# A change to a kernel

A Trainium2 kernel in raw Bass. Each change is traced through the code before it is run; then its result is given, and at the end why.

## The inputs

From the reference program:

~~~python
D_MODEL = 1024
BATCH = 1
SEQ = 256
DEPTH = 1
MIX_WIDTH = D_MODEL
MLA_WIDTH = MIX_WIDTH // 2
RET_WIDTH = MIX_WIDTH - MLA_WIDTH
MLA_HEADS = 4
MLA_NOPE_DIM = 128
MLA_ROPE_DIM = 64
MLA_QK_DIM = MLA_NOPE_DIM + MLA_ROPE_DIM
MLA_V_DIM = MLA_WIDTH // MLA_HEADS
MLA_Q_RANK = 256
MLA_KV_RANK = 128
Q_BLOCK = 128
RET_HEADS = 4
RET_HEAD_DIM = RET_WIDTH // RET_HEADS
RET_CHUNK = 128
MEM_TOKENS = 256
CROSS_HEADS = 4
CROSS_HEAD_DIM = D_MODEL // CROSS_HEADS
N_GROUPS = 4
EXPERTS_PER_GROUP = 8
N_EXPERTS = N_GROUPS * EXPERTS_PER_GROUP
TOP_K = 2
EXPERT_FF = 256
ROPE_BASE = 10000.0
EPS = 1e-6
NEG_INF = -1e30
IN_SPLITS = (MLA_Q_RANK, MLA_KV_RANK, MLA_ROPE_DIM, RET_WIDTH, RET_WIDTH, RET_WIDTH, RET_WIDTH)
IN_COLS = sum(IN_SPLITS)
D_RNN = D_MODEL
RG_HEADS = 4
RG_BLOCK = D_RNN // RG_HEADS
RG_C = 8.0
CONV4_WIDTH = 4
D_CONV = D_MODEL
CONV3_WIDTH = 3
D_FF = ((8 * D_MODEL + 3 * 256 - 1) // (3 * 256)) * 256
PLE_DIM = 256
W_IN = sum(IN_SPLITS_2)
def setup_inputs(seed=0):
    out = dict(first_inputs(seed))
    for name, value in second_inputs(seed + 1).items():
        if name != "x":
            out[name + "_2"] = value
    return out
def setup_inputs(seed=0):
    import zlib
    import numpy as np
    out = dict(_drawn_inputs(seed))
    spreads = {}
    factors = {'mla_q_norm_g': 7.698,
     'mla_kv_norm_g': 8.0,
     'mla_q_qk_g': 8.0,
     'mla_k_qk_g': 8.0,
     'ret_gn_g': 12.741,
     'cross_norm_g': 8.0,
     'mem_norm_g': 4.609,
     'cross_q_qk_g': 4.7,
     'cross_k_qk_g': 5.085,
     'b_rg_r_2': 200.0,
     'b_rg_i_2': 200.0,
     'g_ple_2': 200.0,
     'moe_norm_g': 8.0,
     'router_b_group': 8.0,
     'router_b_expert': 8.0,
     'g_mix_2': 8.0,
     'conv4_b_2': 64.0,
     'w_rg_r_2': 64.0,
     'w_rg_i_2': 38.0,
     'lru_lambda_2': 50.064,
     'g_ffn_2': 47.667,
     'p_2': 8.0,
     'conv4_w_2': 8.0,
     'w_ple_gate_2': 8.0,
     'w_ple_2': 8.0}
    for name, (base, spread) in spreads.items():
        noise = np.random.default_rng([zlib.crc32(name.encode()), seed]).standard_normal(out[name].shape)
        drawn = base * np.exp(spread * noise) if base else spread * noise
        out[name] = __import__('jax').numpy.asarray(drawn.astype(out[name].dtype))
    for name, factor in factors.items():
        out[name] = (out[name] * factor).astype(out[name].dtype)
    return out
~~~

## The kernel

This version passes the check below. Parts that the changes do not touch are left out, as marked.

~~~python
from contextlib import ExitStack
import numpy as np
import concourse.bass as bass
from concourse import mybir
F32 = mybir.dt.float32
F32R = mybir.dt.float32r
I32 = mybir.dt.int32
ALU = mybir.AluOpType
ACT = mybir.ActivationFunctionType
AX = mybir.AxisListType.X
P = 128
D = 1024
T = 2
KD = D // P
EPS = 1e-6
SLOT = 2048
RING = 3
HEADS = 4
NOPE, ROPE, QK = 128, 64, 192
CROSS = 256
GROUPS, PER_GROUP = 4, 8
EXPERTS = GROUPS * PER_GROUP
# ... lines 23 to 25 left out
STRIP = 32
QUAD = P // STRIP
QUADS = EXPERTS // QUAD
QUAD_UNITS = 3 * QUAD
# ... lines 30 to 32 left out
RET = 128
NEG = -1e30
VEC_ROWS = (4 + 3 + 4) * KD
def constants():
    ident = np.eye(P, dtype=np.float32)
    i = np.arange(P)
    mask = np.zeros((P, 2 * P), np.float32)
    mask[:, P:] = np.where(i[None, :] <= i[:, None], 0.0, NEG)
    j, q = np.arange(P)[:, None], np.arange(2 * P)[None, :]
    decay = []
    for h in range(HEADS):
        g = np.log(1.0 - 2.0 ** (-5.0 - h))
        decay.append(np.where(q >= j, np.exp((q - j) * g), 0.0) * RET ** -0.5)
    decay = np.stack(decay, 1).reshape(P, -1)
    inv = [np.float32(10000.0) ** (-np.arange(n, dtype=np.float32) / np.float32(n)) for n in (ROPE // 2, RET // 2)]
# ... lines 48 to 59 stand in the diff
        unit = 2.0 ** (np.floor(np.log2(left)) - 7)
        parts.append(float(np.floor(left / unit) * unit))
        left -= parts[-1]
    return parts + [float(np.float32(left))]
def build(nc, a, out):
    with ExitStack() as ctx:
        program(nc, a, out, ctx)
def program(nc, a, out, ctx):
    def sb(name, shape, dt=F32):
        return ctx.enter_context(nc.sbuf_tensor(name, shape, dt))
    sems = {}
    def sem(name):
        if name not in sems:
            sems[name] = ctx.enter_context(nc.semaphore(name))
        return sems[name]
    bank = [ctx.enter_context(nc.psum_tensor(f"bank{b}", [P, 512], F32)) for b in range(8)]
    def parts(*tensors):
        memory = ExitStack()
        made = [memory.enter_context(nc.sbuf_tensor(name, shape, dt)) for name, shape, dt in tensors]
        return memory, made
    stage = sb("stage", [P, RING, SLOT])
    split_memory, (w_hi, w_lo) = parts(("w_hi", [P, RING, SLOT], F32R), ("w_lo", [P, RING, SLOT], F32R))
    split_memory.close()
    whole = sb("whole", [P, 2 * RING, SLOT])
    x = sb("x", [P, T, D])
    zeros, ones, before_it = (sb(n, [P, P], F32R) for n in ("zeros", "ones", "before_it"))
    xs = sb("xs", [P, T, D])
    turned_memory, (xT_hi, xT_lo, aT_hi, aT_lo, cT_hi, cT_lo) = parts(
        ("xT_hi", [P, KD, 2 * P], F32R), ("xT_lo", [P, KD, 2 * P], F32R), ("aT_hi", [P, 2, 2 * P], F32R),
        ("aT_lo", [P, 2, 2 * P], F32R), ("cT_hi", [P, 3, 2 * P], F32R), ("cT_lo", [P, 3, 2 * P], F32R))
    turned_memory.close()
    return_memory, (rows_unit,) = parts(("rows_unit", [P, SLOT], F32))
    return_memory.close()
    y_hi, y_lo = sb("y_hi", [P, 2, 512], F32R), sb("y_lo", [P, 2, 512], F32R)
    xg = sb("xg", [P, KD, P])
    slot_of = sb("slot_of", [P, T, P])
    token_now = sb("token_now", [P, T, P], F32R)
    hiddenT = sb("hiddenT", [P, 2, P])
# ... lines 98 to 112 stand in the diff
    def gain_of(gain, k):
        return ret_g[:, k - HEADS:k - HEADS + 1] if gain == RET_G else norm_g[:, gain, k:k + 1]
    gather_g = sb("gather_g", [P, KD])
    qn_g = sb("qn_g", [P, 2])
    kvn_g = sb("kvn_g", [P, 1])
    nope_g = sb("nope_g", [P, 2])
    rope_g = sb("rope_g", [P, 2, ROPE])
    cqk_g = sb("cqk_g", [P, 2, 2])
    r_bias = sb("r_bias", [P, CHOICES])
# ... lines 122 to 129 stand in the diff
    conv4_b, half_br, half_bi, lam = (vec[:, (7 + n) * KD:(8 + n) * KD] for n in range(4))
    softplus2 = sb("softplus2", [P, KD])
    sums, inverse, rstd, half_rstd = (sb(n, [P, T]) for n in ("sums", "inverse", "rstd", "half_rstd"))
    ffn_scale = sb("ffn_scale", [P, T])
    result_sums = sb("result_sums", [P, T, 2])
# ... lines 135 to 150 left out
    def over_both(v):
        return v.unsqueeze(1).to_broadcast([P, 2, 256])
# ... lines 153 to 193 left out
    attention_memory.close()
    embed = sb("embed", [P, T, D])
# ... lines 196 to 208 left out
    recurrent_memory.close()
# ... lines 210 to 212 left out
    over_values, over_scores = (eb(n, [P, SLOT])[:] for n in ("over_values", "over_scores"))
    raw_turned = eb("raw_turned", [P, KD, T * P])
    over_latent = [eb(f"over_latent{n}", [P, SLOT])[:] for n in range(2)]
    logits, biased, diffs, exps = (eb(n, [P, T, FIELDS * PER_GROUP]) for n in ("logits", "biased", "diffs", "exps"))
# ... lines 217 to 220 left out
    slot_gates = eb("slot_gates", [P, QUADS, 2])
# ... lines 222 to 225 left out
    over_queries, over_turned = (eb(n, [P, SLOT])[:] for n in ("over_queries", "over_turned"))
    over_hT = over_queries.rearrange("p (a k n) -> p a k n", a=4, k=2)[:, 0]
    expert_memory.close()
# ... lines 229 to 237 left out
    before = []
# ... lines 239 to 250 left out
    U_OUT = len(before)
    U_CQ, U_CO = U_OUT + 4, U_OUT + 8
# ... lines 253 to 276 left out
    def count(u0, per=0, i=0):
# ... lines 278 to 280 left out
    class Stream:
        def __init__(self, places, pairs):
            self.places, self.pairs, self.halved = places, pairs, (0, 1)
# ... lines 284 to 287 left out
        def slot(self, u):
            return stage[:, self.places[u]]
        def uses(self, u, pairs_only=False):
            return sum(self.places[v] == self.places[u] and (not pairs_only or v in self.pairs or v in self.halved) for v in range(u + 1))
        def landings(self, u, per, i, pairs_only=False):
            n = 16 * self.uses(u, pairs_only)
            return i * (16 * self.uses(u + per, pairs_only) - n) + n if per and u + per < len(self.places) else n
        def last_in_slot(self, u):
            return max((v for v in range(u) if self.places[v] == self.places[u]), default=None)
# ... lines 297 to 301 left out
    def load_unit(sp, src, cols, u0, st=main):
        slot_free(sp, st, u0)
        s = st.places[u0]
# ... lines 305 to 308 left out
    def load_both(sp, gate, up, u0, st=main):
        slot_free(sp, st, u0)
        s = st.places[u0]
        half = SLOT // 2
        for dst, src, landed in ((st.slot(u0)[:, 0:half], gate, st.landed), (st.slot(u0)[:, half:SLOT], up, st.up_landed)):
# ... lines 314 to 324 left out
    def split_hi(act, cols, u0, per=0, i=0, st=main):
        s, src = u0 % RING, st.slot(u0)
        act.wait_ge(st.landed[st.places[u0]], st.landings(u0, per, i))
        if u0 >= RING:
            act.wait_ge(st.unit_done, count(u0 - RING + 1, per, i))
        if u0 in st.pairs:
            nc.scalar.activation(beside(w_hi, s, 0), of_both(st, u0, 0), ACT.Copy).then_inc(st.half_ready, 1)
            act.wait_ge(st.up_landed[st.places[u0]], st.landings(u0, per, i, pairs_only=True))
# ... lines 333 to 337 left out
    def split_lo(dve, cols, u0, per=0, i=0, st=main):
# ... lines 339 to 352 left out
    def half_hi(act, u0, n, st=main):
        s, half = u0 % RING, cols_of(u0) // 2
        if n == 0:
            act.wait_ge(st.landed[st.places[u0]], st.landings(u0, 0, 0))
# ... lines 357 to 381 left out
        quarter_hi_ready(dve, u0, q)
        nc.vector.tensor_tensor(w_lo[at], stage[at], w_hi[at].bitcast(F32), ALU.subtract)\
            .then_inc(main.lo_ready if q == 3 else sem("first_lo"), 1)
    HI, LO = [whole[:, s] for s in range(RING)], [whole[:, RING + s] for s in range(RING)]
# ... lines 386 to 392 stand in the diff
    def kind_of(i):
        return i % QUAD_UNITS // QUAD
    def expert_unit(i):
        return rows_unit[:] if i == ROWS_UNIT else places[(i - (i > ROWS_UNIT)) % LAPS]
    def before_in_place(i):
        n = i - (i > ROWS_UNIT) - LAPS
        return n + (n >= ROWS_UNIT)
    def units_here(eng, q, kind):
        eng.wait_ge(units_landed[kind][q % 2], 16 * QUAD * (q // 2 + 1))
    UNITS_DONE = ("gates_done", "ups_done", "downs_done")
    def unit_read(eng, i):
        eng.wait_ge(sem(UNITS_DONE[kind_of(i)]), (2 if kind_of(i) == 2 else 1) * QUAD * (i // QUAD_UNITS + 1))
    def strip(j):
        return slice(STRIP * j, STRIP * j + STRIP)
    products = (["mem_gain"] + [f"mem{n}" for n in range(4)] + [f"kc{n}" for n in range(4)] + ["vec", "gains"]
# ... lines 408 to 412 left out
                + [("qc0", 6), ("qc1", 7), ("qc2", 4), ("qc3", 5), ("cp00", 6), ("cp01", 7),
                   ("co00", 4), ("co01", 5), ("cp10", 6), ("cp11", 7)]
                + [("catc0", 4), ("catc1", 5), ("catc2", 6), ("catc3", 7), ("pT", 6), ("moe0", 4), ("moe1", 5), ("moe2", 6), ("router0", 7), ("router1", 4), ("moe3", 5), ("moe4", 6), ("rank", 7)]
# ... lines 416 to 430 left out
    def product(eng, name):
        b, g = where[name]
        eng.wait_ge(filled[b - 4], g + 1)
        return bank[b]
    def frees(ins, name):
        ins.then_inc(freed[where[name][0] - 4], 1)
    def been_read(eng, name):
        b, g = where[name]
        eng.wait_ge(freed[b - 4], g + 1)
    def row(v):
# ... lines 441 to 447 stand in the diff
    small_loads += [
        (vec_in[0:4 * KD], a["conv4_w_2"][0].rearrange("w (k p) -> (w k) p", p=P)),
        (vec_in[4 * KD:7 * KD], a["conv3_w_2"][0].rearrange("w (k p) -> (w k) p", p=P)),
        (vec_in[7 * KD:8 * KD], a["conv4_b_2"][0].rearrange("(k p) -> k p", p=P)),
        (vec_in[8 * KD:9 * KD], a["b_rg_r_2"][0].rearrange("h (k p) -> (h k) p", p=P)),
        (vec_in[9 * KD:10 * KD], a["b_rg_i_2"][0].rearrange("h (k p) -> (h k) p", p=P)),
        (vec_in[10 * KD:11 * KD], a["lru_lambda_2"][0].rearrange("(k p) -> k p", p=P)),
# ... lines 455 to 457 left out
        (r_bias[:, EXPERTS:], a["router_b_group"].to_broadcast([P, GROUPS])),
        (r_bias[:, 0:EXPERTS], a["router_b_expert"].to_broadcast([P, EXPERTS])),
# ... lines 460 to 462 left out
    for n, g in enumerate(("mla_q_qk_g", "mla_k_qk_g")):
        small_loads.append((nope_g[:, n:n + 1], a[g][0, 0:NOPE].rearrange("(p k) -> p k", k=1)))
        small_loads.append((rope_g[:, n], a[g][:, NOPE:QK].to_broadcast([P, ROPE])))
    for n, g in enumerate(("cross_q_qk_g", "cross_k_qk_g")):
        for k in range(2):
            small_loads.append((cqk_g[:, n, k:k + 1], a[g][0, P * k:P * k + P].rearrange("(p k) -> p k", k=1)))
    for t in range(T):
        small_loads.append((pos_i[:, t:t + 1], a["positions"][0, P * t:P * t + P].rearrange("(p k) -> p k", k=1)))
# ... lines 471 to 498 left out
    def copy_half(eng, name, j, dst, scale):
        b = product(eng, name)
# ... lines 501 to 506 left out
    def by_slots(v):
        return v.rearrange("p t (e s) -> p t e s", e=QUAD)
# ... lines 509 to 511 left out
    def routing(dve, then):
        tt, ts, stt = nc.vector.tensor_tensor, nc.vector.tensor_scalar, nc.vector.scalar_tensor_tensor
        flat = route[:].rearrange("p a n -> p (a n)")
        rows, cells = T * FIELDS, T * FIELDS * PER_GROUP
# ... lines 516 to 519 left out
        def by_row(v):
            return v.rearrange("p (r e) -> p r e", e=PER_GROUP)
        def by_group(v):
            return v.rearrange("p (t g e) -> p t g e", t=T, e=PER_GROUP)
# ... lines 524 to 527 left out
        def across(v):
            return v.unsqueeze(2).to_broadcast([P, rows, PER_GROUP])
# ... lines 530 to 535 left out
        my_group = group_hot.unsqueeze(3).to_broadcast([P, T, GROUPS, PER_GROUP])
        marks = by_group(chosen[:])
        row_weight = first_weight.unsqueeze(1).to_broadcast([P, rows, PER_GROUP])
        def largest(dst, src):
            return nc.vector.tensor_reduce(dst, src, AX, ALU.max)
        def choose():
            score = flat_of(biased)
            for t in range(T):
                ins = stt(biased[:, t, 0:CHOICES], product(dve, f"router{t}")[:, 0:CHOICES], rstd[:, t:t + 1], r_bias[:], ALU.mult, ALU.add)
# ... lines 545 to 553 left out
            tt(experts_of(weights), first_weight.unsqueeze(1).unsqueeze(1).to_broadcast([P, T, GROUPS, PER_GROUP]), my_group, ALU.mult)
# ... lines 555 to 561 left out
            then(tt(rows_of, rows_of, by_token(best_mine).to_broadcast([P, T, EXPERTS]), ALU.is_equal))
            tt(marks, experts_of(equal), experts_of(hot1_mine), ALU.add).then_inc(sem("experts_chosen"), 1)
        def differences():
            for t in range(T):
                been_read(dve, f"router{t}")
            then(largest(best_logit, by_row(flat_of(logits))))
            tt(by_row(flat_of(diffs)), by_row(flat_of(logits)), across(best_logit), ALU.subtract).then_inc(sem("route_diffs"), 1)
        def number_slots():
            dve.wait_ge(sem("experts_chosen"), 1)
            b = product(dve, "rank")
            then(stt(flat_of(hot_rank), b[:, 0:T * EXPERTS], 1.0, chosen[:].bitcast(F32), ALU.add, ALU.mult))
        def keep_counts():
# ... lines 574 to 580 stand in the diff
            dve.wait_ge(sem("norm_half"), nth(NORMS, "moe"))
            then(tt(gate_scale[:], half_rstd[:], rstd[:], ALU.mult))
        def weigh():
            dve.wait_ge(sem("route_exps"), 1)
            ge, ee = exps[:, :, EXPERTS:CHOICES], exps[:, :, 0:EXPERTS]
# ... lines 586 to 596 left out
            nc.vector.tensor_copy(token_gates[:, :, :, 1], half_rstd[:].unsqueeze(2).to_broadcast([P, T, EXPERTS])).then_inc(sem("token_gates"), 1)
            tt(token_gates[:, :, :, 0], chosen_exps, by_token(group_sum).to_broadcast([P, T, EXPERTS]), ALU.mult).then_inc(sem("token_gates"), 1)
        def count_overflow():
            been_read(dve, "rank")
            then(ts(counts[:], counts[:], STRIP + 0.5, None, ALU.is_gt))
# ... lines 602 to 605 left out
    def store(eng, t, at):
        eng.dma_start(out[0].rearrange("(t p) d -> p t d", p=P)[:, t, at], embed[:, t, at]).then_inc(sem("stored"), 16)
    block = ctx.enter_context(nc.Block())
    @block.sync
    def _(sp):
# ... lines 611 to 619 left out
        def load_expert(sp, i):
            q, kind = i // QUAD_UNITS, kind_of(i)
            src = experts_w[kind][QUAD * q + i % QUAD]
            sp.dma_start(expert_unit(i), src).then_inc(units_landed[kind][q % 2], 16)
        def load_last_downs(c, landed):
            for i in range(QUADS * QUAD_UNITS - QUAD, QUADS * QUAD_UNITS):
                unit_read(sp, before_in_place(i))
                src = experts_w[2][i % QUAD + EXPERTS - QUAD]
# ... lines 628 to 633 left out
        load_unit(sp, *before[1], 1)
        load_unit(sp, *before[2], 2)
        sp.dma_start(x[:], a["x"][0].rearrange("(t p) d -> p t d", p=P)).then_inc(sem("x_loaded"), 16)
        for u in range(3, U_MOE):
            load_unit(sp, *before[u], u)
# ... lines 639 to 645 stand in the diff
                load_both(sp, *both_of(e, half), u0, st)
            def step(i):
                n = 3 * i
                both(i + 1, 0, base + n + 2)
                both(i + 1, 1, base + n + 3)
                load_unit(sp, down_of(i), 2048, base + n + 4, st=st)
            both(0, 0, base)
            both(0, 1, base + 1)
# ... lines 654 to 681 stand in the diff
        load_last_downs(0, units_landed[2][1])
        load_last_downs(1, sem("last_halves"))
        w_in2 = a["w_in_2"][0].rearrange("(k p) n -> p k n", k=KD)
        rg = [a[w][0].rearrange("h (k p) n -> h p k n", k=2) for w in ("w_rg_r_2", "w_rg_i_2")]
        def load_head(h, j):
            u, group = U_HEADS + UNITS_HEAD * h + j, HEAD_GROUPS[j]
            if group is None:
                load_unit(sp, rg[j != RG_R][h:h + 1].rearrange("h p k n -> p (h k) n"), 512, u)
# ... lines 690 to 696 stand in the diff
            sp.wait_ge(sem("over_started"), 1)
            with sp.Fori(0, EXPERTS) as e:
                sp.wait_ge(sem("over_started"), e + 1)
                for dst, src in zip((over_latent[0], over_latent[1], over_scores), experts_w):
# ... lines 701 to 718 left out
    def _(pool):
        nc.gpsimd.memset(one_col[:], 1.0).then_inc(sem("ones_set"), 1)
        pool.wait_ge(sem("x_loaded"), 16)
        for dst, src in small_loads:
            pool.dma_start(dst, src).then_inc(sem("constants_loaded"), 16)
        product(pool, "rs2")
# ... lines 725 to 731 left out
        pool.dma_start(fin_g[:], row(a["g_final_2"]).to_broadcast([P, D])).then_inc(sem("last_loaded"), 16)
    @block.scalar
    def _(act):
# ... lines 735 to 763 left out
        def high_parts(name, gain, pairs=range(4)):
            for n in pairs:
                b = product(act, f"{name}{n}")
# ... lines 767 to 783 left out
        def copy_to(dst, name, rows=P, **kw):
            b = product(act, name)
            n = int(np.prod(dst.shape[1:]))
# ... lines 787 to 793 left out
        been_read(act, "mem_gain")
# ... lines 795 to 809 left out
        def tables():
            act.wait_ge(sem("constants_loaded"), 16 * len(small_loads))
            act.wait_ge(sem("angles"), 1)
            nc.scalar.activation(trig[:, 1].rearrange("p t n -> p (t n)"), angle[:, 0], ACT.Sin)
            nc.scalar.activation(angle[:, 1], angle[:, 0], ACT.Abs).then_inc(sem("angles_abs"), 1)
            act.wait_ge(sem("angles"), 2)
            nc.scalar.activation(trig[:, 0].rearrange("p t n -> p (t n)"), angle[:, 2], ACT.Sin).then_inc(sem("trig"), 1)
# ... lines 817 to 827 left out
        for c in range(2):
            if c:
                splits_to(U_LAT + 1)
                been_read(act, "gains")
# ... lines 832 to 910 left out
        def query_positions():
            b = product(act, "qr")[:, :].rearrange("p (n t) -> p n t", n=2)
# ... lines 913 to 959 left out
        splits_to(U_CO + 1)
# ... lines 961 to 982 left out
        half_hi(act, U_CO + 1, 0)
        turned_queries(0)
        half_hi(act, U_CO + 1, 1)
# ... lines 986 to 998 left out
        half_hi(act, U_CO + 2, 0)
        probs(1, 0)
        probs(1, 1)
        half_hi(act, U_CO + 2, 1)
        split[0] = U_CO + 3
        high_parts("catc", None, (0, 1))
        high_parts("catc", None, (2, 3))
        been_read(act, "vec")
# ... lines 1007 to 1009 left out
        splits_to(U_CO + 4)
        warm_up(ACT.Sqrt)
        def turned_high(n, to, cols):
            return nc.scalar.activation(to, product(act, f"moe{n}")[:, 0:cols].rearrange("p (k q) -> p k q", k=to.shape[1]), ACT.Copy)
# ... lines 1014 to 1029 left out
        for t in range(T):
            frees(nc.scalar.activation(logits[:, t, 0:CHOICES], product(act, f"router{t}")[:, 0:CHOICES], ACT.Copy, scale=rstd[:, t:t + 1]),
# ... lines 1032 to 1037 left out
        def swiglu(name, base, steps, scale_of):
# ... lines 1039 to 1045 left out
            def step(i, first=False):
                if not first:
                    split_hi(act, SLOT, base + 4, 3, i - 1)
                split_hi(act, SLOT, base + 2, 3, i)
                tanhs(i)
                split_hi(act, SLOT, base + 3, 3, i)
                high(i)
            step(0, first=True)
            with act.Fori(1, steps - 1) as i:
                step(i)
            split_hi(act, SLOT, base + 1 + 3 * (steps - 1))
            split_hi(act, SLOT, base + 3 * steps - 1)
            tanhs(steps - 1)
            high(steps - 1, cT_hi)
            split_hi(act, SLOT, U_GATE)
        def expert_quad(q):
# ... lines 1062 to 1065 left out
            act.wait_ge(sem("ups_done"), QUAD * (q + 1))
# ... lines 1067 to 1069 left out
            for c in range(2):
                act.wait_ge(sem("downs_done"), QUAD * (2 * q + c + 1))
                nc.scalar.activation(y_hi[:, c], bank[4 + c][:, :], ACT.Copy).then_inc(sem("expert_y_hi"), 1)
        def embed_copies(t):
            for c in range(2):
                act.wait_ge(sem("embed_filled"), 2 * t + c + 1)
                nc.scalar.activation(embed[:, t, 512 * c:512 * c + 512], bank[EMBED_BANKS[c]][:, :], ACT.Copy).then_inc(sem("embed_copied"), 1)
        for q in range(QUADS):
# ... lines 1078 to 1083 left out
        def first_columns_hi(f):
            u, s = U_HEADS, U_HEADS % RING
            if f == 0:
                act.wait_ge(main.landed[s], main.landings(u, 0, 0))
                act.wait_ge(sem("gates_done"), QUAD * QUADS)
# ... lines 1089 to 1093 left out
        with act.If(over_flag > 0):
            with act.Fori(0, EXPERTS) as e:
# ... lines 1096 to 1098 left out
                act.wait_ge(sem("over_turned"), e + 1)
# ... lines 1100 to 1115 left out
        act.wait_ge(sem("ups_done"), QUAD * QUADS)
        split_hi(act, SLOT, U_HEADS + C_CONV)
        with act.Fori(0, HEADS) as h:
# ... lines 1119 to 1130 left out
            nc.scalar.activation(y_sq[:], y_in[:], ACT.Square, scale=float(np.sqrt(0.044715))).then_inc(sem("y_squared"), 1)
# ... lines 1132 to 1134 left out
            nc.scalar.activation(y_tanh[:], y_sq[:], ACT.Tanh, scale=float(np.sqrt(2 / np.pi))).then_inc(sem("gelu_tanh"), 1)
# ... lines 1136 to 1153 left out
            split_hi(act, SLOT, U_HEADS + 9, UNITS_HEAD, h)
# ... lines 1155 to 1158 left out
            split_hi(act, SLOT, U_HEADS + 10, UNITS_HEAD, h)
            act.wait_ge(sem("gates_scaled"), h * 2 + 2)
            nc.scalar.activation(gc_tanh[:], gc_tanh[:], ACT.Tanh, scale=0.5).then_inc(sem("gc_tanh"), 1)
            split_hi(act, SLOT, U_HEADS + 11, UNITS_HEAD, h)
# ... lines 1163 to 1207 left out
        last = embed[:, 1, END_FIRST]
        nc.scalar.activation(last, last, ACT.Copy, scale=inverse[:, 1:2]).then_inc(sem("result_half"), 1)
# ... lines 1210 to 1212 left out
    def _(dve):
# ... lines 1214 to 1223 left out
        tt, ts, stt = nc.vector.tensor_tensor, nc.vector.tensor_scalar, nc.vector.scalar_tensor_tensor
        def inverse_of(dst, src, width, ready, n, signal):
            dve.wait_ge(sem(ready), n)
            then(ts(dst, src, 1.0 / width, EPS, ALU.mult, ALU.add))
# ... lines 1228 to 1248 left out
        def halves(name):
            dve.wait_ge(sem("norm_rstd"), NORMS.index(name) + 1)
            ts(half_rstd[:], rstd[:], 0.5, None, ALU.mult).then_inc(sem("norm_half"), 1)
# ... lines 1252 to 1255 left out
        def rope(src, dst, lo, hi, ta, tb, heads=HEADS):
            n = hi - lo
            cos, sin = (trig[:, w, :, lo:hi].unsqueeze(2).to_broadcast([P, T, heads, n]) for w in (0, 1))
# ... lines 1259 to 1269 left out
        been_read(dve, "mem_gain")
# ... lines 1271 to 1286 left out
        for m in range(8):
            part_ = k_cross[:, m // 4, 256 * (m % 4):256 * (m % 4) + 256]
            ins = ts(part_, part_, head_rstd[:, m:m + 1], None, ALU.mult)
        ins.then_inc(sem("row_scaled"), 1)
        splits_to(7)
        dve.wait_ge(sem("constants_loaded"), 16 * len(small_loads))
        then(nc.vector.tensor_copy(pos_f[:], pos_i[:]))
        for t in range(T):
            ins = ts(angle[:, 0, 96 * t:96 * t + 96], inv_freq, pos_f[:, t:t + 1], None, ALU.mult)
        then(ins)
        then(ts(angle[:, 3], angle[:, 0], float(np.float32(1 / (2 * np.pi))), MAGIC, ALU.mult, ALU.add))
        then(ts(angle[:, 3], angle[:, 3], MAGIC, None, ALU.subtract))
        for piece in two_pi_parts():
            then(stt(angle[:, 0], angle[:, 3], -piece, angle[:, 0], ALU.mult, ALU.add))
        ts(angle[:, 0], angle[:, 0], PI_BELOW, -PI_BELOW, ALU.min, ALU.max).then_inc(sem("angles"), 1)
        splits_to(U_LAT)
        dve.wait_ge(sem("angles_abs"), 1)
        ts(angle[:, 2], angle[:, 1], -1.0, float(np.float32(np.pi / 2)), ALU.mult, ALU.add).then_inc(sem("angles"), 1)
# ... lines 1305 to 1313 left out
        ts(lat_inv[:, 0:2], lat_sums[:, 0:2], 1.0 / 256, EPS, ALU.mult, ALU.add)
        then(ts(lat_inv[:, 2:4], lat_sums[:, 2:4], 1.0 / 128, EPS, ALU.mult, ALU.add))
        nc.vector.reciprocal(lat_inv[:], lat_inv[:]).then_inc(sem("row_inverse"), 1)
        dve.wait_ge(sem("row_rstd"), nth(ROW_ROOTS, "lat"))
        for t in range(T):
            ts(latent[:, t, 0:256], latent[:, t, 0:256], lat_rstd[:, t:t + 1], None, ALU.mult)
            ins = ts(latent[:, t, 256:384], latent[:, t, 256:384], lat_rstd[:, 2 + t:3 + t], None, ALU.mult)
# ... lines 1321 to 1328 left out
        dve.wait_ge(sem("trig"), 1)
# ... lines 1330 to 1336 left out
        nc.vector.tensor_copy(k_mla[:, :, :, NOPE:QK], latent[:, :, 384:448].unsqueeze(2).to_broadcast([P, T, HEADS, ROPE]))\
# ... lines 1338 to 1341 left out
        then(tt(k_gained, latent[:, :, 384:448].unsqueeze(2), rope_g[:, 1].unsqueeze(1).unsqueeze(1).to_broadcast([P, T, 1, ROPE]), ALU.mult))
# ... lines 1343 to 1346 left out
        product(dve, "rk0")
        product(dve, "rk1")
        gained = heads4(flat3(hidden[:]), ROPE)
        then(tt(gained, q_mla[:, :, :, NOPE:QK], rope_g[:, 0].unsqueeze(1).unsqueeze(1).to_broadcast([P, T, HEADS, ROPE]), ALU.mult))
        rope(gained, qk_r[0], 0, 32, heads4(tmp_a[:, 0:256], 32), heads4(tmp_b[:, 0:256], 32)).then_inc(sem("qk_turned"), 1)
        for n in range(2):
            b = product(dve, f"rs{n}")
            frees(tt(r_s0[:, 2 * n:2 * n + 2], b[:, :].rearrange("p (h q) -> p h q", h=2), decay[:, 2 * n:2 * n + 2], ALU.mult), f"rs{n}")
        b = product(dve, "rs2")
        frees(tt(r_s1, b[:, :].rearrange("p (h q) -> p h q", h=HEADS), decay[:, :, 0:P], ALU.mult), "rs2")
        inverse_of(head_inv[:, 8:16], head_sums[:, 8:16], QK, "row_sums", nth(ROW_SUMS, "k"), "row_inverse")
        dve.wait_ge(sem("row_rstd"), nth(ROW_ROOTS, "k"))
        k_rstd = head_rstd[:, 8:16].rearrange("p (t h) -> p t h", t=T).unsqueeze(3)
        tt(k_mla[:, :, :, 0:NOPE], k_mla[:, :, :, 0:NOPE], k_rstd.to_broadcast([P, T, HEADS, NOPE]), ALU.mult)
        tt(qk_r[1], k_turned.to_broadcast([P, T, HEADS, ROPE]), k_rstd.to_broadcast([P, T, HEADS, ROPE]), ALU.mult)\
            .then_inc(sem("qk_turned"), 1)
        splits_to(U_RG + 2)
        for t in range(T):
            b = product(dve, f"ro{t}")
# ... lines 1366 to 1371 left out
        then(ts(gn_inv[:], gn_mv[:, :, 1], EPS, None, ALU.add))
# ... lines 1373 to 1375 left out
        for t in range(T):
            b = bank[where[f"ro{t}"][0]]
            for h in range(HEADS):
                m = 4 * t + h
                ins = ts(xs[:, t, 512 + 128 * h:640 + 128 * h], b[:, 128 * h:128 * h + 128], gn_mv[:, m, 0:1],
                         gn_rstd[:, m:m + 1], ALU.subtract, ALU.mult)
            frees(ins, f"ro{t}")
        been_read(dve, "ro1")
        dve.wait_ge(sem("row_rstd"), nth(ROW_ROOTS, "q"))
        ts(q_scale[:], head_rstd[:, 0:8], QK ** -0.5, None, ALU.mult)
# ... lines 1386 to 1396 left out
        def masked(n):
            b, at = product(dve, f"s{n}"), 0 if n == 0 else 2 + 2 * n
            heads, keys = (HEADS, P) if n == 0 else (2, 2 * P)
            part_ = scores[:, 512 * n:512 * n + 512].rearrange("p (h k) -> p h k", h=heads)
            frees(tt(part_, b[:, :].rearrange("p (h k) -> p h k", h=heads),
                     mask[:, 2 * P - keys:].unsqueeze(1).to_broadcast([P, heads, keys]), ALU.add), f"s{n}")
            been_read(dve, f"s{n}")
# ... lines 1404 to 1439 left out
        splits_to(U_CO + 1)
        def turned_queries(n):
            b = product(dve, f"qc{n}")
            for j in range(2):
                ins = ts(q_crossT[:, 2 * n + j], b[:, 256 * j:256 * j + 256], cqk_g[:, 0, j:j + 1], None, ALU.mult)
            frees(ins, f"qc{n}")
        def cross_top(p, t):
            b, m = cross_bank(p, t), 4 * t + 2 * p
            dve.wait_ge(sem("cross_scored"), 2 * p + t + 1)
            then(nc.vector.tensor_reduce(top[:, m:m + 2], b[:, :].rearrange("p (h k) -> p h k", h=2), AX, ALU.max))
            stt(neg_top[:, m:m + 2], top[:, m:m + 2], -1.0, q_scale[:, m:m + 2], ALU.mult, ALU.mult).then_inc(sem("cross_top"), 1)
        def cross_out(p, t):
            b, m = product(dve, f"co{p}{t}"), 4 * t + 2 * p
            ins = tt(xs[:, t, 512 * p:512 * p + 512].rearrange("p (h d) -> p h d", h=2),
                     b[:, :].rearrange("p (h d) -> p h d", h=2),
                     exp_inv[:, m:m + 2].unsqueeze(2).to_broadcast([P, 2, CROSS]), ALU.mult)
# ... lines 1456 to 1460 left out
        def cross_probs(p, t):
            cross_inverse(p, t)
            m, part_ = 4 * t + 2 * p, c_scores[:, t, 2 * p:2 * p + 2]
            tt(part_, part_, exp_inv[:, m:m + 2].unsqueeze(2).to_broadcast([P, 2, CROSS]), ALU.mult).then_inc(sem("cross_probs"), 1)
# ... lines 1465 to 1472 left out
        half_lo(dve, U_CO + 1, 0)
        turned_queries(1)
        half_lo(dve, U_CO + 1, 1)
        dve.wait_ge(unit_done, U_CQ + 4)
        ts(q_cross[:, 1, 512:1024], pair(C_CQ + 1)[1][:, :], rstd[:, 1:2], None, ALU.mult).then_inc(sem("row_scaled"), 1)
# ... lines 1478 to 1481 left out
        then(ts(q_scale[:], head_rstd[:, 0:8], CROSS ** -0.5, None, ALU.mult))
# ... lines 1483 to 1493 left out
        half_lo(dve, U_CO + 2, 0)
        low_parts("catc", None, (0, 1))
        half_lo(dve, U_CO + 2, 1)
        split[0] = U_CO + 3
        low_parts("catc", None, (2, 3))
        splits_to(U_CO + 4)
        dve.wait_ge(sem("lambda_exp"), 1)
        y, z, w, s = (lam_t[:, n] for n in (1, 2, 3, 4))
        then(ts(z, y, 2.0, None, ALU.add))
# ... lines 1503 to 1505 left out
        then(ts(s, w, 1.0 / 19, None, ALU.mult))
# ... lines 1507 to 1509 left out
        then(ts(softplus2[:], lam, -1.0, 0.0, ALU.mult, ALU.max))
        then(stt(softplus2[:], s, 2.0, softplus2[:], ALU.mult, ALU.add))
        then(ts(softplus2[:], softplus2[:], 2.0, None, ALU.mult))
        ts(decay_rate, softplus2[:], -2.0, None, ALU.mult)
# ... lines 1514 to 1521 stand in the diff
        then(ins)
        add_chunk(0, C_CO, U_CO + 2, "x_cross")
        def add_tile(t):
            dst = x[:, t, 512:1024]
# ... lines 1526 to 1533 left out
        dve.wait_ge(unit_done, U_CO + 4)
# ... lines 1535 to 1548 left out
        def gather_scaled(q):
            for n in range(2):
                dve.wait_ge(sem("expert_gathered"), 2 * q + n + 1)
                ks = slice(4 * n, 4 * n + 4)
                tt(xg[:, ks], bank[4 + n][:, :].rearrange("p (k s) -> p k s", k=4), gather_g[:, ks].unsqueeze(2).to_broadcast([P, 4, P]), ALU.mult)\
# ... lines 1554 to 1557 left out
        def swiglu(name, base, steps, gate_of):
# ... lines 1559 to 1569 left out
            def step(i, first=False):
                if not first:
                    split_lo(dve, SLOT, base + 4, 3, i - 1)
                split_lo(dve, SLOT, base + 2, 3, i)
                hiddens(i)
                split_lo(dve, SLOT, base + 3, 3, i)
                low(i)
            step(0, first=True)
            with dve.Fori(1, steps - 1) as i:
                step(i)
            split_lo(dve, SLOT, base + 1 + 3 * (steps - 1))
            hiddens(steps - 1)
            split_lo(dve, SLOT, base + 3 * steps - 1)
            low(steps - 1, cT_lo, cT_hi)
            split_lo(dve, SLOT, U_GATE)
# ... lines 1585 to 1588 left out
        def expert_quad(q):
            if q < QUADS - 1:
# ... lines 1591 to 1596 left out
            if q < QUADS - 1:
# ... lines 1598 to 1606 left out
        for q in range(QUADS):
            if q == QUADS - 1:
# ... lines 1609 to 1621 left out
        with dve.If(over_flag > 0):
            for name in ("x_moe0", "x_moe1"):
                dve.wait_ge(sem(name), 2)
            stt(left_gates[:], hot_rank[:], STRIP + 0.5, token_gates[:, :, :, 0], ALU.is_gt, ALU.mult)
            dve.wait_ge(sem("over_blocks"), KD)
            for k in range(KD):
                ins = ts(raw_turned[:, k], bank[4 + k // 2][:, 256 * (k % 2):256 * (k % 2) + 256], gather_g[:, k:k + 1], None, ALU.mult)
# ... lines 1629 to 1642 left out
        split_lo(dve, SLOT, U_HEADS + 1)
# ... lines 1644 to 1647 left out
        nc.vector.tensor_copy(row_wide, rstd[:].unsqueeze(2).to_broadcast([P, T, P])).then_inc(sem("row_wide"), 1)
# ... lines 1649 to 1651 left out
        split_lo(dve, SLOT, U_HEADS + C_CONV)
        b = product(dve, "scales")
# ... lines 1654 to 1656 left out
        been_read(dve, "scales")
        with dve.Fori(0, HEADS) as h:
# ... lines 1659 to 1663 left out
            def unit(j):
                split_lo(dve, 512 if j in (RG_R, RG_I) else SLOT, U_HEADS + j, UNITS_HEAD, h)
# ... lines 1666 to 1675 left out
            for f in range(2):
                ins = ts(rx[:, f], xpad[:, f, 0:256], col(conv4_w, 0, f), col(conv4_b, 0, f), ALU.mult, ALU.add)
# ... lines 1678 to 1696 left out
            for f in range(2):
                ins = ts(conv3[:, f], cpad[:, f, 0:256], col(conv3_w, 0, f), None, ALU.mult)
# ... lines 1699 to 1707 left out
            ts(q_inv[:], decay_a[:], 0.5, 0.5, ALU.mult, ALU.add)
            split_lo(dve, SLOT, U_HEADS + 9, UNITS_HEAD, h)
# ... lines 1710 to 1729 left out
            split_lo(dve, SLOT, U_HEADS + 10, UNITS_HEAD, h)
# ... lines 1731 to 1733 left out
            split_lo(dve, SLOT, U_HEADS + 11, UNITS_HEAD, h)
# ... lines 1735 to 1764 left out
        def gated(n, t, at):
            dve.wait_ge(sem("ple_tanh"), n)
            g, e, dst = (v[:, t, at] for v in (ple_gate, embed, x))
# ... lines 1768 to 1770 left out
        def result_inverse():
            dve.wait_ge(sem("norm_sums"), len(NORMS) + 1)
            then(tt(sums[:, 0:1], result_sums[:, 0, 0:1], result_sums[:, 0, 1:2], ALU.add))
            then(ts(inverse[:, 0:1], sums[:, 0:1], 1.0 / D, EPS, ALU.mult, ALU.add))
            nc.vector.reciprocal(inverse[:, 0:1], inverse[:, 0:1]).then_inc(sem("norm_inverse"), 1)
        def result(t, at, by):
            return stt(embed[:, t, at], x[:, t, at], by, fin_g[:, at], ALU.mult, ALU.mult)
        def with_gain(at):
            return tt(embed[:, 1, at], x[:, 1, at], fin_g[:, at], ALU.mult)
# ... lines 1780 to 1795 left out
        ts(sums[:, 1:2], sums[:, 1:2], 1.0 / D, EPS, ALU.mult, ALU.add).then_inc(sem("norm_inverse"), 1)
# ... lines 1797 to 1803 left out
        ts(embed[:, 1, left], embed[:, 1, left], inverse[:, 1:2], None, ALU.mult).then_inc(sem("result"), 1)
        result(1, END_SECOND, inverse[:, 1:2]).then_inc(sem("result"), 1)
    @block.tensor
    def _(pe):
# ... lines 1808 to 1820 left out
        def transpose(o, src):
            return nc.tensor.transpose(o, src, ident)
# ... lines 1823 to 1825 left out
        def half_unit(u, c, h, xt):
# ... lines 1827 to 1833 left out
            been_read(pe, f"{xt}{2 * h}")
# ... lines 1835 to 1841 left out
        def wide_unit(u, c, h, cols, th, tl, xt=None, last=None, before={}, by_halves=False):
# ... lines 1843 to 1846 left out
            for k in range(2 if by_halves else 0, 4):
# ... lines 1848 to 1854 left out
                if xt is not None and k % 2 == 0:
# ... lines 1856 to 1858 left out
                    been_read(pe, f"{xt}{n}")
# ... lines 1860 to 1866 left out
        def first_unit(u):
            outs = [pair(C_K)[t][:, :] for t in range(T)]
            for k in range(4):
# ... lines 1870 to 1883 left out
                if k % 2 == 0:
                    been_read(pe, f"mem{n}")
# ... lines 1886 to 1935 left out
        def turn_constants():
            pe.wait_ge(sem("constants_loaded"), 16 * len(small_loads))
# ... lines 1938 to 2101 left out
        def cross_scores(p, t):
# ... lines 2103 to 2109 left out
            ins.then_inc(sem("cross_scored"), 1)
# ... lines 2111 to 2159 left out
        def last_columns(t, before={}):
# ... lines 2161 to 2186 left out
        pe.wait_ge(lo_ready, U_CO + 4)
        last_columns(0).then_inc(sem("cross_tile"), 1)
        turn("moe", x, [("x_cross", 1)], (0, 1))
        pe.wait_ge(sem("router_ready"), 2)
# ... lines 2191 to 2195 left out
        last_columns(1, before={1: lambda: turn_tile(0), 3: first_products}).then_inc(unit_done, 1)
# ... lines 2197 to 2222 left out
        def columns(q, kind):
            units = [QUAD_UNITS * q + QUAD * kind + j for j in range(QUAD)]
# ... lines 2225 to 2249 left out
        def down(q):
            units = [QUAD_UNITS * q + QUAD * 2 + j for j in range(QUAD)]
            units_here(pe, q, 2)
            pe.wait_ge(sem("hidden_copied"), q + 1)
            pe.wait_ge(sem("rows_ready"), 2 * min(q + 2, QUADS))
            for c in range(2):
                if q == QUADS - 1 and c:
                    pe.wait_ge(sem("last_halves"), 16 * QUAD)
                for k in range(2):
                    at = D * k + 512 * c
                    for j, i in enumerate(units):
                        ins = mm(bank[4 + c][strip(j), :], hiddenT[:, k, strip(j)], expert_unit(i)[:, at:at + 512], start=k == 0, stop=k == 1)
                        if k == 1:
                            ins.then_inc(sem("downs_done"), 1)
# ... lines 2264 to 2307 left out
        def overflow_experts():
# ... lines 2309 to 2318 left out
            with pe.Fori(0, EXPERTS) as e:
# ... lines 2320 to 2331 left out
                ins.then_inc(sem("over_turned"), 1)
# ... lines 2333 to 2338 left out
            for n in range(4):
                mm(bank[n][:, :], zeros[:], y_hi[:, 0], start=False, stop=True).then_inc(sem("over_returned"), 1)
# ... lines 2341 to 2415 left out
        def head(h, first=False):
# ... lines 2417 to 2467 left out
        head(0, first=True)
# ... lines 2469 to 2477 left out
        def gate_tile(o, t, c, half, first=0):
# ... lines 2479 to 2518 left out
~~~

## The check

Each version is built for the chip and then run in the instruction-level simulator with its race detector on. The run must end, and the outputs must be finite and agree with the reference within bounds. A version can fail by a data race, a semaphore race, a deadlock, NaN or inf, wrong values, a read of memory that it has not written, or a refusal by the build. The simulator fills memory that was never written with NaN and refuses most reads of bytes that still belong to an earlier tile.

## Change 1, to the kernel above

~~~diff
--- before.py
+++ after.py
@@ -48,12 +48,13 @@
     inv = np.broadcast_to(np.concatenate(inv), (P, 96))
     first = np.broadcast_to(np.arange(PER_GROUP, 0, -1), (P, PER_GROUP))
     earlier = np.triu(np.ones((P, P)), 1)
-    slots = np.broadcast_to(np.arange(2 * P), (P, 2 * P))
-    return np.concatenate([ident, mask, decay, inv, first, earlier, slots], 1).astype(np.float32)
+    slots = np.broadcast_to(np.arange(1, STRIP + 1), (P, STRIP))
+    return np.concatenate([ident, first, slots, earlier, mask, decay, inv], 1).astype(np.float32)
 MAGIC = 1.5 * 2.0 ** 23
 PI_BELOW = 3.1415925
 HEAD_LINKS = 15
-CONST_COLS = P + 2 * P + HEADS * 2 * P + 96 + PER_GROUP + 3 * P
+KEPT_COLS = P + PER_GROUP + STRIP
+SPENT_COLS = P + 2 * P + HEADS * 2 * P + 96
 def two_pi_parts():
     left, parts = 2 * np.pi, []
     for _ in range(3):
@@ -98,15 +99,15 @@
     sb("unused", [P, 256])
     ple_w = sb("ple_w", [P, SLOT])
     p_turned = sb("p_turned", [P, 2, 2 * P])
-    const = sb("const", [P, CONST_COLS])
+    const = sb("const", [P, KEPT_COLS])
     ident = const[:, 0:P]
-    mask = const[:, P:3 * P]
-    decay = const[:, 3 * P:11 * P].rearrange("p (h q) -> p h q", h=HEADS)
-    inv_freq = const[:, 11 * P:11 * P + 96]
-    at_tables = 11 * P + 96 + PER_GROUP
-    first_weight = const[:, 11 * P + 96:at_tables]
-    earlier, place_numbers = const[:, at_tables:at_tables + P], const[:, at_tables + P:]
-    slot_numbers = place_numbers[:, 0:P]
+    first_weight, slot_numbers = const[:, P:P + PER_GROUP], const[:, P + PER_GROUP:]
+    spent_memory, (spent, trig, vec_in) = parts(("spent", [P, SPENT_COLS], F32), ("trig", [P, 2, T, 96], F32), ("vec_in", [VEC_ROWS, P], F32))
+    spent_memory.close()
+    spent_unit = sb("spent_unit", [P, SLOT])
+    earlier, mask = spent[:, 0:P], spent[:, P:3 * P]
+    decay = spent[:, 3 * P:11 * P].rearrange("p (h q) -> p h q", h=HEADS)
+    inv_freq = spent[:, 11 * P:]
     norm_g = sb("norm_g", [P, 7, KD])
     ret_g = sb("ret_g", [P, HEADS])
     MEM_G, ATTN_G, CROSS_G, MOE_G, MIX_G, FFN_G, PLE_G, RET_G = range(8)
@@ -122,8 +123,6 @@
     r_w = sb("r_w", [P, KD, CHOICES])
     pos_i = sb("pos_i", [P, T], I32)
     pos_f = sb("pos_f", [P, T])
-    trig = sb("trig", [P, 2, T, 96])
-    vec_in = sb("vec_in", [VEC_ROWS, P])
     vec = sb("vec", [P, VEC_ROWS])
     conv4_w = vec[:, 0:4 * KD]
     conv3_w = vec[:, 4 * KD:7 * KD]
@@ -386,7 +385,7 @@
     ROWS_UNIT = 7
     def whole_of(v):
         return v[:].rearrange("p t n -> p (t n)")
-    places = [over_latent[0], over_latent[1], over_turned, over_queries, over_scores, whole_of(embed), over_values,
+    places = [spent_unit[:], over_latent[0], over_latent[1], over_turned, over_queries, over_scores, whole_of(embed), over_values,
               stage[:, 2], stage[:, 0], stage[:, 1], whole_of(x), HI[2], LO[2], HI[0], LO[0], HI[1], LO[1], whole_of(raw_turned)]
     LAPS = len(places)
     units_landed = [[sem(f"{kind}_landed{n}") for n in range(2)] for kind in ("gates", "ups", "downs")]
@@ -441,7 +440,7 @@
         return v.rearrange("(o n) -> o n", o=1)
     first_loads = [(ident, a["const"][:, 0:P]),
                    (mem_gain_in, a["mem_norm_g"][0].rearrange("(k p) -> k p", p=P))]
-    small_loads = [(const[:, P:], a["const"][:, P:])]
+    small_loads = [(spent[:], a["const"][:, KEPT_COLS:]), (const[:, P:], a["const"][:, P:KEPT_COLS])]
     for n, g in enumerate(("attn_norm_g", "cross_norm_g", "moe_norm_g", "g_mix_2", "g_ffn_2", "g_ple_2")):
         small_loads.append((gain_in[KD * n:KD * n + KD], a[g][0].rearrange("(k p) -> k p", p=P)))
     small_loads.append((gather_g[:], a["moe_norm_g"][0].rearrange("(p k) -> p k", k=KD)))
@@ -574,7 +573,7 @@
             dve.wait_ge(sem("experts_counted"), 1)
             frees(nc.vector.tensor_copy(counts[:], bank[3][:, 0:EXPERTS]), "rank")
         def fill_slots(q):
-            tt(by_slots(slot_of[:]), slot_numbers[:, 1:STRIP + 1].unsqueeze(1).unsqueeze(1).to_broadcast([P, T, QUAD, STRIP]),
+            tt(by_slots(slot_of[:]), slot_numbers.unsqueeze(1).unsqueeze(1).to_broadcast([P, T, QUAD, STRIP]),
                hot_rank[:, :, QUAD * q:QUAD * q + QUAD].unsqueeze(3).to_broadcast([P, T, QUAD, STRIP]), ALU.is_equal)\
                 .then_inc(sem("slots_filled"), 1)
         def scale_gates():
@@ -639,7 +638,7 @@
             if u == U_CO:
                 sp.wait_ge(sem("x_attn"), 1)
                 sp.dma_start(ple_w[:], a["w_ple_2"][0].rearrange("(p k) n -> p (k n)", k=2)).then_inc(sem("ple_loaded"), 16)
-                for i in (0, 1, 2):
+                for i in (1, 2, 3):
                     load_expert(sp, i)
         def swiglu_loads(both_of, down_of, base, steps, st=main):
             def both(e, half, u0):
@@ -654,28 +653,30 @@
             for i in range(steps - 1):
                 step(i)
             load_unit(sp, down_of(steps - 1), 2048, base + 3 * steps - 1, st=st)
+        sp.wait_ge(sem("router_ready"), 2)
+        load_expert(sp, 0)
         sp.wait_ge(lo_ready, U_CO + 2)
+        load_expert(sp, 9)
+        sp.wait_ge(sem("cross_scored"), 4)
+        load_expert(sp, 4)
+        load_expert(sp, 6)
+        been_read(sp, "cp11")
+        load_expert(sp, 5)
+        product(sp, "catc3")
         load_expert(sp, 8)
-        sp.wait_ge(sem("cross_scored"), 4)
-        load_expert(sp, 3)
-        load_expert(sp, 5)
-        been_read(sp, "cp11")
-        load_expert(sp, 4)
-        product(sp, "catc3")
-        load_expert(sp, 6)
-        for u, i in ((U_CO + 2, 9), (U_CO + 3, 10)):
+        for u, i in ((U_CO + 2, 10), (U_CO + 3, 11)):
             sp.wait_ge(lo_ready, u + 1)
             load_expert(sp, i)
-        for u, units in ((U_CO + 1, (12, 13)), (U_CO + 2, (14, 15)), (U_CO + 3, (ROWS_UNIT, 16, 17))):
+        for u, units in ((U_CO + 1, (13, 14)), (U_CO + 2, (15, 16)), (U_CO + 3, (ROWS_UNIT, 17, 18))):
             sp.wait_ge(unit_done, u + 1)
             for i in units:
                 load_expert(sp, i)
         for t in range(T):
             product(sp, f"router{t}")
-        load_expert(sp, 18)
+        load_expert(sp, 19)
         sp.wait_ge(sem("norm_sums"), nth(NORMS, "moe"))
         sp.wait_ge(sem("x_kept"), 4)
-        load_expert(sp, 11)
+        load_expert(sp, 12)
         for i in range(LAPS + 1, QUADS * QUAD_UNITS - QUAD):
             unit_read(sp, before_in_place(i))
             load_expert(sp, i)
@@ -690,7 +691,7 @@
             else:
                 load_unit(sp, w_in2[:, :, bass.ds(h * 256 + group * D, 256)], 2048, u)
         over_flag = overflow(sp)
-        sp.wait_ge(sem("downs_done"), 2 * QUAD * (QUADS - 1))
+        sp.wait_ge(sem("gates_done"), QUAD * QUADS)
         for j in range(RING):
             load_head(0, j)
         with sp.If(over_flag > 0):
@@ -1514,8 +1515,8 @@
         tt(r_w[:], r_w[:], norm_g[:, MOE_G].unsqueeze(2).to_broadcast([P, KD, CHOICES]), ALU.mult).then_inc(sem("router_ready"), 1)
         ts(half_br, half_br, 0.5, None, ALU.mult)
         then(ts(half_bi, half_bi, 0.5, None, ALU.mult))
-        ts(ones[:], slot_numbers, 0.0, 1.0, ALU.mult, ALU.add)
-        ts(zeros[:], slot_numbers, 0.0, None, ALU.mult)
+        ts(ones[:], ident, 0.0, 1.0, ALU.mult, ALU.add)
+        ts(zeros[:], ident, 0.0, None, ALU.mult)
         nc.vector.tensor_copy(before_it[:], earlier).then_inc(sem("router_ready"), 1)
         for v in (biased, logits):
             ins = nc.vector.memset(v[:], ABSENT)
~~~

### Trace

1. Hunks in order.
 - `constants()`: columns become ident, first, slots (1..32), earlier, mask, decay, inv. `KEPT_COLS` and `SPENT_COLS` replace `CONST_COLS`.
 - Allocation: `const` shrinks. `spent`, `trig` and `vec_in` are allocated, closed, and covered by `spent_unit`.
 - The later `trig` and `vec_in` tensors go.
 - `places` gains `spent_unit[:]` at index 0.
 - `small_loads` splits the constant load in two.
 - `fill_slots` uses the whole `slot_numbers`.
 - SP renumbers its expert loads, adds a `router_ready` wait with unit 0, and moves the head wait to `gates_done`.
 - `ones` and `zeros` derive from `ident`.

2. Constant columns. Kept is 128 + 8 + 32 = 168. Spent is 128 + 256 + 1024 + 96 = 1504. In `spent`, earlier is 0:128, mask 128:384, decay 384:1408, inv_freq 1408:1504. This is the concatenation order after column 168, so both DMAs have matching widths and every view reads its own constant.

3. Slot numbers. The old slice `slot_numbers[:, 1:STRIP + 1]` held 1..32. The new table is `np.arange(1, STRIP + 1)`, also 1..32 and 32 wide, matching the broadcast to `[P, T, QUAD, STRIP]`. `ones` and `zeros` read `ident`, [128,128] finite fp32, with the same output shape. The result is the same.

4. Space. Under the cover: 1504 + 384 + 128 = 2016 columns, within 2048. Old total for these tensors was 1896 + 384 + 128 = 2408 columns; the new one is 168 + 2048 = 2216, so 768 bytes per partition are given back. `vec_in` has 88 rows but takes its columns on all partitions, which the sum includes.

5. May unit 0 overwrite a live constant? SP issues it after `sp.wait_ge(sem("router_ready"), 2)`. The second increment hangs on `tensor_copy(before_it[:], earlier)`, the last printed reader of `earlier`. Mask, decay, inv_freq and trig are read in `masked`, the `rs` products, the angles and `rope`, all earlier on the Vector queue. The Trainium skill states that queue is strict FIFO. `vec_in` is read by TensorE for product `vec`; ScalarE passes `been_read(act, "vec")`, and Vector waits for `lambda_exp` before the `router_ready` increments. The reads come first.

6. Can that wait block SP for ever? It follows the loop `for u in range(3, U_MOE)`, so every unit that `splits_to(U_CO + 4)` needs has been issued. The printed Vector path to `router_ready` waits on no expert load. No cycle appears there.

7. Unit to place now: 0 spent, 1 and 2 latents, 3 over_turned, 4 over_queries, 5 over_scores, 6 embed, 7 rows, 8 over_values, 9..11 stage 2, 0, 1, 12 x, 13..18 HI/LO for slots 2, 0, 1, 19 raw_turned. Every old initial load moved up one number under the same guard: 8→9 after `lo_ready`, 3→4 and 5→6 after `cross_scored`, 4→5 after `cp11`, 6→8 after `catc3`, 18→19 after the routers, 11→12 after `x_kept`. The rows unit keeps number 7 and its guard. Units 0 to 19 are each loaded once.

8. Recycling, `LAPS = 19`. Unit 20: n = 0, predecessor 0, place 19 % 19 = 0. Unit 27: n = 7, predecessor 8, place 26 % 19 = 7. Unit 91: n = 71, predecessor 72, place 90 % 19 = 14, and unit 72 has 71 % 19 = 14. The mapping agrees at first, middle and last trips.

9. Could a shared landing semaphore now count quad q before quad q-2 was awaited? A steady load waits for unit i-19: same-kind units of quad q-2 are at i-24, so the wait reaches the next kind. For j = 0 the old i-18 falls in that same kind, and `unit_read` waits for the whole kind. SP issues in order, so the earliest wait of each group has not weakened. Only individual loads such as j = 2 relax, behind that same j = 0 wait.

10. Last quad. Gates 84..87 sit in over_values, stage 2, 0, 1. Ups 88..91 sit in x, HI2, LO2, HI0. Downs 92..95 sit in LO0, HI1, LO1, raw_turned. Previously gates were in HI2, LO2, HI0, LO0. The stage slots are freed by gates, so the new SP wait `gates_done >= QUAD * QUADS` = 32 covers the head loads.

11. Does ScalarE overwrite HI too soon? Besides the landing of its unit, `first_columns_hi` still waits only for `gates_done` 32, yet HI2 and HI0 now hold ups. But it is defined after `for q in range(QUADS)`, so it can run only after that loop. `expert_quad(q)` waits `ups_done` at 4(q+1) and `downs_done` up to 4(2q+2); for q = 7 these are 32 and 64, the end of all weight reads, since `down` raises 8 per quad. The loop body is left out; if it calls `expert_quad(7)`, the shorter wait is harmless. `w_lo` is a subtraction from `w_hi`, so it follows that split and covers LO0 and LO1.

12. Embed last holds unit 83, a down of quad 6; before it was unit 78, an up. `embed_copies` waits only `embed_filled` in print. Any call placed after `expert_quad(6)` on ScalarE follows `downs_done` 56. The call sites are left out.

13. `x` last holds unit 88, and the sum that rewrites it needs the returned rows of all quads. Buffers that overlay raw_turned in the recurrent phase now depend on the last downs. Their first writers, perhaps in lines 1609 to 1621, are left out.

14. Weighing. Constants, space, guards and place arithmetic close on printed lines. The riskiest accesses are the ScalarE write of HI under a wait for gates and the writes of embed; the `downs_done` waits inside `expert_quad` close both if the loop calls it in the natural order. A data race there is the main alternative. The forecast is a pass with moderate confidence.

Verdict before the run: it passes the check (chance of passing: 68 in 100).

### Result

The version passed the check.

## Why change 1 passed

A near version failed with a data race:

~~~text
RaceCondition: Single-core race (core 0)
WRITE(stage) without proper synchronization with prior op WRITE(stage) that updates gates_landed1 to 224, but this WRITE only waited on gates_landed1 >= 192. Both are SDMA packets (numbered per (queue, engine) ring, over the whole run, in the order their producers registered them): prior is packets on HWDGE queue of SP (qSPDynamicHW) engines 0,1,2,3,4,5,6,7,8,9,10,11,12,13,14,15 (#123 on engine 0); current is packets on HWDGE queue of SP (qSPDynamicHW) engines 0,1,2,3,4,5,6,7,8,9,10,11,12,13,14,15 (#138 on engine 0): same ring (engine 0), but no packet from #123 up to (not including) #138 carr [cut]
[cut]
~~~

From that version to this one:

~~~diff
--- before.py
+++ after.py
@@ -692,5 +692,5 @@
                 load_unit(sp, w_in2[:, :, bass.ds(h * 256 + group * D, 256)], 2048, u)
         over_flag = overflow(sp)
-        sp.wait_ge(sem("downs_done"), 2 * QUAD * (QUADS - 1))
+        sp.wait_ge(sem("gates_done"), QUAD * QUADS)
         for j in range(RING):
             load_head(0, j)
~~~

The easiest place to break was SP's reload of `stage` for the head units. With `spent_unit[:]` first in `places`, `LAPS` is 19 and the last gates, units 84 to 87, land in `over_values`, `stage[:, 2]`, `stage[:, 0]` and `stage[:, 1]`. SP's `sp.wait_ge(sem("gates_done"), QUAD * QUADS)` waits for 32. The gate products of quad 7 follow their landings, the fourth use of `gates_landed1`, value 256, so those slots have been filled and read before `load_head` writes.

The near version waited for `downs_done` 56, which covers only quads 0 to 6. The message says that the later `stage` write had only `gates_landed1 >= 192`, while the prior one raises it to 224. 192 is three quads of 64 (1, 3 and 5); 224 is the second load of quad 7, unit 85, in `stage[:, 2]`. The message is cut, but the one line that differs is the wait just before the `load_head` loads, the next printed writes of `stage` on SP, so the later write is one of them.

Before the change `LAPS` was 18 and `stage` last held units 80 to 82, downs of quad 6, which 56 covered. The deciding rule is the skill's: two DMAs on one engine or queue are not ordered in their writes; sharing one is no substitute for a wait on the first one's completion semaphore. The message agrees.

The trace in hindsight. The forecast was right. Step 10 decided it: it put units 85 to 87 in stage 2, 0, 1 and named the `gates_done` 32 wait as the cover. It did not say that the former 56 would leave those loads unlanded, which the near version shows. On recount one phrase is off: step 7 says that every old initial load moved up one number, but its own 6→8 moves up two, past the rows unit 7; the places and guards it lists are right. Step 14 put the riskiest accesses at HI and embed; the near run failed at `stage`.

Step 11 rests on the left-out body of the quad loop, step 12 on unseen call sites, step 13 on unseen lines, and step 6 on the unprinted `U_MOE`. The pass settles those doubts for the simulator's run only; the chip was not run.

To carry over. When a buffer is added to a rotating list of places, recompute which unit last occupies each place, and check that the wait before the next user of that place covers that unit's kind and quad, landing included.
